# A change to a kernel

A Trainium2 kernel in raw Bass. Each change is traced through the code before it is run; then its result is given, and at the end why.

## The inputs

From the reference program:

~~~python
D_MODEL = 1024
BATCH = 1
SEQ = 256
DEPTH = 1
DEC_BATCH = 8
DEC_SEQ = 8
PAST_LEN = 1024
PAGE_SIZE = 128
HEAD_DIM = 64
N_FOX_HEADS = 8
N_MOBA_HEADS = 8
FOX_WIDTH = N_FOX_HEADS * HEAD_DIM
MOBA_WIDTH = N_MOBA_HEADS * HEAD_DIM
IN_WIDTH = 3 * FOX_WIDTH + N_FOX_HEADS + 3 * MOBA_WIDTH
FOX_QBLOCK = 128
MOBA_BLOCK = 256
MOBA_TOPK = 3
MOBA_QCHUNK = 16
T5_BUCKETS = 32
T5_MAX_DIST = 128
N_GROUPS = 4
EXPERTS_PER_GROUP = 8
N_EXPERTS = N_GROUPS * EXPERTS_PER_GROUP
TOPK_IN_GROUP = 2
D_EXPERT = D_MODEL // 4
MOE_ROW_BLOCK = 128
RMS_EPS = 1e-6
kernel_name = 'hymba_fox_moba_hmoe_decode_step'
~~~

The reference program's inputs, by name, type and shape:

~~~text
x_prompt: float32 [1, 256, 1024]
x_sample: float32 [8, 8, 1024]
cache_fox_k: float32 [1, 80, 128, 8, 64]
cache_fox_v: float32 [1, 80, 128, 8, 64]
cache_fox_logf: float32 [1, 80, 128, 8]
cache_moba_k: float32 [1, 80, 128, 8, 64]
cache_moba_v: float32 [1, 80, 128, 8, 64]
page_table: int32 [8, 8]
c_prompt: float32 [1, 1024]
c_sample: float32 [8, 1024]
w_ada: float32 [1, 1024, 6144]
b_ada: float32 [1, 6144]
g_attn: float32 [1, 1024]
w_in: float32 [1, 1024, 3080]
b_forget: float32 [1, 8]
g_out_fox: float32 [1, 512]
g_out_moba: float32 [1, 512]
t5_bias: float32 [32, 8]
w_out: float32 [1, 1024, 1024]
g_ffn: float32 [1, 1024]
w_router_group: float32 [1, 1024, 4]
b_router_group: float32 [1, 4]
w_router_expert: float32 [1, 1024, 32]
b_router_expert: float32 [1, 32]
w1: float32 [1, 32, 1024, 256]
w3: float32 [1, 32, 1024, 256]
w2: float32 [1, 32, 256, 1024]
g_final: float32 [1024]
~~~

## The kernel

This version passes the check below. Parts that the changes do not touch are left out, as marked.

~~~python
from contextlib import ExitStack
import numpy as np
import concourse.bass as bass
from concourse import mybir
F32 = mybir.dt.float32
I32 = mybir.dt.int32
U32 = mybir.dt.uint32
ALU = mybir.AluOpType
ACT = mybir.ActivationFunctionType
AX = mybir.AxisListType
P = 128
D = 1024
KC = D // P
NP = 256
NB = 8
# ... lines 16 to 25 left out
NSEQ = NB + 1
# ... lines 27 to 37 left out
MOD_SHIFT1, MOD_SCALE1, MOD_GATE1, MOD_SHIFT2, MOD_SCALE2, MOD_GATE2 = range(6)
CONST = {}
_at = 0
for _n, _w in [("ident", P), ("ones", P), ("pick", P), ("pick_own", P), ("causal", 2 * P), ("before", P),
# ... lines 42 to 53 left out
def make_constants():
# ... lines 55 to 59 left out
    put("ident", k == m)
# ... lines 61 to 89 left out
def make_sequence_onehot():
    seq = np.concatenate([np.zeros(NP, int), 1 + np.arange(NS) // NQ])
    return (np.arange(NSEQ)[:, None] == seq[None, :]).astype(np.float32)
def trunk_kernel(nc, ins, outs):
# ... lines 94 to 104 left out
    with ExitStack() as ctx:
        def sb(name, shape, dt=F32):
            return ctx.enter_context(nc.sbuf_tensor(name, shape, dt))
# ... lines 108 to 113 left out
        ring = sb("ring", [P, RS * SLOT])
# ... lines 115 to 117 left out
        work = sb("work", [P, 19456])
        early = work[:, 13824:13824 + NEARLY]
        xh = sb("xh", [P, 2 * KC * NT])
# ... lines 121 to 129 left out
        cst = sb("cst", [P, NCONST])
# ... lines 131 to 133 left out
        ident, ones = const("ident"), const("ones")
        modT = sb("modT", [P, 6 * KC, NSEQ])
        parT = sb("parT", [P, 72])
        wfg = sb("wfg", [P, KC, H])
        wr = sb("wr", [P, KC, NG + NE])
        brow = sb("brow", [P, NG + NE])
        bfg = sb("bfg", [H, 1])
        t5 = sb("t5", [BUCKETS, H])
        t5_far = sb("t5_far", [P, H])
        rstd = sb("rstd", [P, NT])
        lfT = sb("lfT", [H, NT])
        lft = sb("lft", [P, 3, H])
        tables = sb("tables", [P, NB * PAGES], I32)
        table = tables[0:1, :]
        page_no = sb("page_no", [P, 1], I32)
        v_row = sb("v_row", [P, 2 * NB], I32)
        def region(a, n):
            return work[:, a:a + n]
# ... lines 152 to 155 left out
        kt = [region(at, 4096).rearrange("p (c n) -> p c n", c=PC) for at in (10240, 1024)]
# ... lines 157 to 160 left out
        moba_tab = region(14336, H * NP).rearrange("p (h t) -> p h t", h=H)
        p_nat = region(14336, D + NS)
        p_turn = region(15424, D).rearrange("p (q t m) -> p q t m", q=2, t=4)
        p_own = work[0:NS, 16448:16448 + P]
        o_nat = region(16576, 2 * P)
        pick_b = [region(16832 + 256 * i, P) for i in range(2)]
        pick_own_b = [work[0:NS, 16960 + 256 * i:16960 + 256 * i + P] for i in range(2)]
        fox_tab0 = region(16384, H * P).rearrange("p (h t) -> p h t", h=H)
        logf_raw = region(16384, 512)
        logf_tb = region(16896, 512)
        logf_pages = region(5120, PAGE * H)
        logf_turned = region(5120 + PAGE * H, PAGE * H)
        suffix = region(17408, 512)
        near = work[64:, 17920:17920 + P + NQ]
# ... lines 175 to 181 stand in the diff
        par_row = work[0:72, 8832:8832 + P]
        dist_oh = work[0:BUCKETS, 3 * D:3 * D + REV + FWD]
        sq1 = region(0, KC * NT).rearrange("p (k t) -> p k t", k=KC)
        sq = region(14336, KC * NT).rearrange("p (k t) -> p k t", k=KC)
        h_sort = region(0, KC * SORTED).rearrange("p (k t) -> p k t", k=KC)
        h_tok = region(5632, 3 * D).rearrange("p (t d) -> p t d", t=3)
        h_rows = region(5632, ASSIGN // P * D).rearrange("p (j d) -> p j d", j=ASSIGN // P)
        x_tok2 = region(11264, 3 * D).rearrange("p (t d) -> p t d", t=3)
        y_st = region(14336, D).rearrange("p (a n) -> p a n", a=2)
        h_cur = region(16384, 2 * KC * BLK).rearrange("p (a k t) -> p a k t", a=2, k=KC)
        g_tok = xh[:, 0:3 * D].rearrange("p (t d) -> p t d", t=3)
        g2_row = work[0:NSEQ, 17408:17408 + D]
        seq_oh = work[0:NSEQ, 18432:18432 + NT]
        gfin = region(9728, D)
        y_a = region(0, 3 * D).rearrange("p (t d) -> p t d", t=3)
# ... lines 197 to 203 stand in the diff
        max5, pen5, bias5, sum5 = [stat[:, 12 + 5 * i:17 + 5 * i] for i in range(4)]
        low1, drop1, top1, inv1 = [stat[:, 32 + i:33 + i] for i in range(4)]
        tab_sum = stat[:, 36:40]
        lg = small[:, 0:108].rearrange("p (t n) -> p t n", t=3)
        rt = sb("rt", [P, 254])
        pr_m = rt[:, 0:8].rearrange("p (a n) -> p a n", a=4)
        pr_l = rt[:, 8:16].rearrange("p (a n) -> p a n", a=4)
        pr_p = [(pr_s[:, 0, 0:P], pr_s[:, 0, P:]), (pr_s[:, 1, 0:P], pr_s[:, 1, P:]),
                (small[:, 256:256 + P], small[:, 256 + P:640]), (p_half[:, 0:P], rstd[:, 0:2 * P])]
        g8 = rt[:, 0:24].rearrange("p (t n) -> p t n", t=3)
        gm8 = rt[:, 24:48].rearrange("p (t n) -> p t n", t=3)
        e8 = rt[:, 48:72].rearrange("p (t n) -> p t n", t=3)
        em8 = rt[:, 72:96].rearrange("p (t n) -> p t n", t=3)
        gidf = rt[:, 96:120].rearrange("p (t n) -> p t n", t=3)
# ... lines 218 to 227 left out
        gi8 = sb("gi8", [P, 3, 8], U32)
        ei8 = sb("ei8", [P, 3, 8], U32)
        posu = sb("posu", [P, 6], U32)
        y_row = sb("y_row", [P, NE], U32)
        slotu = sb("slotu", [P, 6], U32)
        sel_e = small[:, 108:204].rearrange("p (t n) -> p t n", t=3)
        A = region(16064, 192).rearrange("p (a t n) -> p a t n", a=2, t=3)
        Asum = small[:, 204:300].rearrange("p (t n) -> p t n", t=3)
        rank = small[:, 300:396].rearrange("p (t n) -> p t n", t=3)
        tmp3 = small[:, 396:492].rearrange("p (t n) -> p t n", t=3)
        place_m = small[:, 492:588].rearrange("p (t n) -> p t n", t=3)
# ... lines 239 to 249 left out
        sq_early = [region(17408, NP), region(17408 + NP, NP), small[:, 0:NP], small[:, NP:2 * NP]]
        root_load = small[:, 639:640]
# ... lines 252 to 257 left out
        start_i = sb("start_i", [1, NE], I32)
        ov_i = sb("ov_i", [1, 2 * MAXOV], I32)
        nov_i = sb("nov_i", [1, 1], I32)
        assert MAXOV == 9
        ps = [ctx.enter_context(nc.psum_tensor(f"ps{i}", [P, 512], F32)) for i in range(8)]
# ... lines 263 to 272 left out
        names = """fin_x fin_scaled v_row pool_set page_in c_exp ada_half ada_row mod_tp head_tp head_ev x_tp
            x_ev_a x_ev_v sq_done ssq_done var_done sqrt_done mod_ev h_done fg_mm fg_v fg_a proj_mm proj_a
            proj_v ktok_tp ktok_ev out_fox out_moba lf_tp lf_ev f_ready f_dma t5_mm t5_ev w_dma tab_dma
            near_in tab_mm tab_rows logf_in logf_pre suf_mm suf_done pr_smm pr_max pr_exp pr_norm pr_tp
            pr_pt pr_pv pr_out o_init q_zero q_set kt_tp kt_a kt_v pick_set cb_mm cb_done s_mm bias_set
# ... lines 278 to 282 left out
        S = {n: sem(n) for n in names}
# ... lines 284 to 288 left out
            return (e, 1) if e <= ES else ((e - ES - 1) % ES, (e - ES - 1) // ES + 2)
        def place_in_turn(turn, k):
            return (k + 1) % ES, turn + 2 + (k + 1) // ES
        PROJ = ([(True, 2, j * P, j) for j in range(8)]
                + [(False, 3, 0, (0, t)) for t in range(3)] + [(True, 3, W + j * P, 8 + j) for j in range(4)]
                + [(True, 4, j * P, 12 + j) for j in range(4)] + [(False, 4, W, (1, t)) for t in range(3)])
        def proj_evac(r):
            transposed, _, _, d = PROJ[r]
            if transposed:
                return qkT[:, d, :], ps[r % 4][:, 0:NT], HD ** -0.5 if d // 4 % 2 == 0 else 1.0
            g, t = d
            n = TILES[t][1]
            return v_tok[0:n, g, t, :], ps[r % 4][0:n, :], 1.0
        def tok_evac(r):
# ... lines 303 to 308 stand in the diff
        WIN_SLOT = {2: 0, 3: 1, 4: 2}
        WIN_IN = {2: 1, 3: 4, 4: 2}
        def key_evac(p, j):
            g, c, q = j // 8, j % 8 // 2, j % 2
            return (kt[g][:, c, 512 * q:512 * q + 512].rearrange("p (a t x) -> p t a x", a=2, t=4),
                    ps[4 + j % 4][:, :].rearrange("p (t a x) -> p t a x", a=2, t=4))
        OUT_ROUNDS = ([(m, 0, NP) for m in range(4)] + [(m, 0, NT) for m in range(4, KC)]
                      + [(m, NP, NT) for m in range(4)])
        OUT_BANK = [4, 5, 6, 7, 2, 3, 4, 5, 6, 7, 2, 3]
        KEY_BANK = [5, 5, 5, 6, 4, 6]
        @block.sync
        def _(sp):
            sp.dma_start(c_row[0:1, :], c_prompt).then_inc(c_in, 16)
            sp.dma_start(c_row[1:NSEQ, :], c_sample).then_inc(c_in, 16)
# ... lines 323 to 513 left out
        def _(act):
            act.dma_start(x_tok[:, 0:2, :], x_prompt[0].rearrange("(t p) d -> p t d", p=P)).then_inc(x_in, 16)
            act.dma_start(x_tok[0:NS, 2, :], x_sample.rearrange("b i d -> (b i) d")).then_inc(x_in, 16)
            at = 0
            for v, n in ((b_ada, 48), (g_attn, 8), (g_ffn, 8), (g_out_fox, 4), (g_out_moba, 4)):
                act.dma_start(par_row[at:at + n, :], v[0].rearrange("(a p) -> a p", p=P)).then_inc(par_in, 16)
                at += n
            act.wait_ge(S["head_tp"], 1)
            nc.scalar.activation(c_sig, ps[4][:, 0:KC * NSEQ], ACT.Exp, scale=-1.0).then_inc(S["c_exp"], 1)
            for k in range(0, KC, 2):
                act.wait_ge(S["x_tp"], k + 1)
                nc.scalar.copy(xT[:, k, :], ps[k % 4][:, 0:NT]).then_inc(S["x_ev_a"], 1)
            for k in range(KC):
                act.wait_ge(*((S["x_ev_a"], k // 2 + 1) if k % 2 == 0 else (S["x_ev_v"], k // 2 + 1)))
                if k == 0:
                    act.wait_ge(S["head_ev"], 2)
# ... lines 530 to 538 stand in the diff
            ada_evac(0)
            ada_evac(1)
            def proj_round(r):
                act.wait_ge(S["proj_mm"], r + 1)
                dst, src, scale = proj_evac(r)
                nc.scalar.activation(dst, src, ACT.Copy, scale=scale).then_inc(S["proj_a"], 1)
            def value_rows_out(g):
                vp, vs, done = ((o_fv_p, o_fv_s, S["out_fox"]), (o_mv_p, o_mv_s, S["out_moba"]))[g]
                vpv = vp[0, 0].rearrange("(t p) h d -> p t (h d)", p=P)
                for t in range(2):
                    act.dma_start(vpv[:, t, :], v_tok[:, g, t, :]).then_inc(done, 16)
                act.dma_start(vs[0].rearrange("b i h d -> (b i) (h d)"), v_tok[0:NS, g, 2, :]).then_inc(done, 16)
            def key_rows_out(g):
                kp, ks_, done = ((o_fk_p, o_fk_s, S["out_fox"]), (o_mk_p, o_mk_s, S["out_moba"]))[g]
# ... lines 553 to 558 left out
            def set_queries(g):
                act.wait_ge(S["q_zero"], g + 1)
                for r in range(2):
                    rows = slice(64 * r, 64 * r + 64)
                    at = 16 * g + 8 * r
                    last = nc.scalar.copy(q_blk[rows, g, :, :, at:at + 8],
# ... lines 565 to 576 left out
            act.wait_ge(S["logf_pre"], 1)
            proj_round(8)
            ada_evac(2)
            proj_round(10)
            act.wait_ge(S["proj_v"], 5)
            act.wait_ge(S["proj_a"], 6)
            value_rows_out(0)
            act.wait_ge(S["f_dma"], 16)
            act.dma_start(fox_tab, scr_f.partition_broadcast(P)).then_inc(S["tab_dma"], 16)
            act.wait_ge(S["lf_ev"], 1)
            act.dma_start(o_fl_p[0, 0].rearrange("(t p) h -> p t h", p=P), lft[:, 0:2, :]).then_inc(S["out_fox"], 16)
            act.dma_start(o_fl_s[0].rearrange("b i h -> (b i) h"), lft[0:NS, 2, :]).then_inc(S["out_fox"], 16)
            proj_round(12)
            key_rows_out(0)
# ... lines 591 to 600 stand in the diff
            value_rows_out(1)
            key_rows_out(1)
            def prompt_turned(n):
                act.wait_ge(S["pr_tp"], n + 1)
                if n >= 2:
                    act.wait_ge(S["pr_pv"], n // 2)
                nc.scalar.copy(pr_pt[:, n % 2, :], ps[4 + n % 2][:, 0:384]).then_inc(S["pr_pt"], 1)
            def prompt_exp(n):
                act.wait_ge(S["pr_max"], 3 * (n + 1))
                for j in range(2):
                    nc.scalar.activation(pr_p[n % 4][j], pr_p[n % 4][j], ACT.Exp,
                                         bias=pr_m[:, n % 4, j:j + 1], accum_out=pr_l[:, n % 4, j:j + 1]
                                         ).then_inc(S["pr_exp"], 1)
            for p in range(9):
# ... lines 615 to 620 stand in the diff
                if p == 5:
                    set_queries(1)
                    nc.scalar.copy(k_own[:, 0:PC, :], qkT[:, PC:2 * PC, NP:])
                    nc.scalar.copy(k_own[:, PC:, :], qkT[:, 3 * PC:4 * PC, NP:]).then_inc(S["q_set"], 1)
            def pick(p):
                nc.scalar.activation(pick_b[p % 2], const("pick"), ACT.Copy, scale=const("of_seq")[:, p:p + 1])
                nc.scalar.activation(pick_own_b[p % 2], const("pick_own", NS), ACT.Copy,
                                     scale=const("of_seq_own", NS)[:, p:p + 1]).then_inc(S["pick_set"], 1)
            def turned_keys(p, j0, j1):
                for j in range(j0, j1, 2):
                    act.wait_ge(S["kt_tp"], 16 * p + j + 1)
                    dst, src = key_evac(p, j)
                    nc.scalar.copy(dst, src).then_inc(S["kt_a"], 1)
            def pair_exp(p):
                act.wait_ge(S["bias_set"], p + 1)
                for n in range(4):
                    q, a = n // 2, n % 2
                    nc.scalar.activation(
                        p_nat[:, 512 * q:512 * q + 512].rearrange("p (t a x) -> p a t x", a=2, t=4)[:, a],
                        ps[q][:, 256 * a:256 * a + 256].rearrange("p (t x) -> p t x", t=4), ACT.Exp,
                        bias=bias5[:, n:n + 1], accum_out=sum5[:, n:n + 1])
                nc.scalar.activation(p_nat[:, D:], ps[2][:, 0:NS], ACT.Exp, bias=bias5[:, 4:5],
                                     accum_out=sum5[:, 4:5]).then_inc(S["p_exp"], 1)
            def pair_turned(p):
                for q in range(2):
                    act.wait_ge(S["p_tp"], 3 * p + q + 1)
                    nc.scalar.copy(p_turn[:, q], ps[6 + q][:, :].rearrange("p (t m) -> p t m", t=4)
                                   ).then_inc(S["p_ev"], 1)
                act.wait_ge(S["p_tp"], 3 * p + 3)
# ... lines 650 to 655 stand in the diff
                    nc.scalar.activation(sq_early[j], oT[:, g * PC + j, 0:NP], ACT.Square).then_inc(S["osq"], 1)
            def prompt_roots():
                for g in range(2):
                    act.wait_ge(S["var_done"], 2 + g)
                    nc.scalar.activation(mr_p[g], mr_p[g], ACT.Sqrt).then_inc(S["sqrt_done"], 1)
            pick(0)
            turned_keys(0, 0, 16)
            pick(1)
            turned_keys(1, 0, 8)
            pair_exp(0)
            turned_keys(1, 8, 16)
            for p in range(NB):
                if 0 < p < NB - 1:
                    turned_keys(p + 1, 0, 16)
# ... lines 670 to 695 left out
            for k in range(KC):
                act.wait_ge(S["h2_normed"], k + 1)
                a, b = [modT[:, m * KC + k, 0:1] for m in (MOD_SCALE2, MOD_SHIFT2)]
                nc.scalar.activation(hT[:, k, 0:NP], hT[:, k, 0:NP], ACT.Identity, scale=a, bias=b
                                     ).then_inc(S["h2_prompt"], 1)
            for r in range(12):
                act.wait_ge(S["htok_tp"], r + 1)
                dst, src = tok_evac(r)
                nc.scalar.copy(dst, src).then_inc(S["htok_ev"], 1)
# ... lines 705 to 709 left out
            for hf in range(2):
                nc.scalar.copy(g2_row[:, 512 * hf:512 * hf + 512], ps[6 + hf][0:NSEQ, :]).then_inc(S["g2_ev"], 1)
            def gate_rows(r):
                act.wait_ge(S["gt_mm"], r + 1)
                t, hf = r // 2, r % 2
                n = TILES[t][1]
                nc.scalar.copy(g_tok[0:n, t, 512 * hf:512 * hf + 512], ps[4 + r % 2][0:n, :]).then_inc(S["gt_ev"], 1)
            for r in range(6):
                gate_rows(r)
            for j in range(ASSIGN // P):
                act.wait_ge(S["sort_tp"], 2 * j + 1)
                nc.scalar.copy(h_sort[:, 0:4, j * P:(j + 1) * P],
# ... lines 722 to 728 left out
            def block_turned(e, par):
                act.wait_ge(S["hid_tp"], e + 1)
                nc.scalar.copy(hid_t[:, par, :, :], ps[6][:, 0:P].rearrange("p (f t) -> p f t", f=FC)
                               ).then_inc(S["hid_t"], 1)
            def block_y_act(par, before, k, used):
# ... lines 734 to 736 left out
                nc.scalar.copy(y_st[0:BLK, par, :], ps[2 + par][0:BLK, :]).then_inc(S["y_ev_a"], 1)
            def store_overflow(i):
                act.wait_ge(S["y_ev_a"], i + NE + 1)
                act.wait_ge(S["y_ev_v"], i + NE + 1)
                for hf in range(2):
                    act.dma_start(scr_y[bass.ds(i * BLK + ASSIGN, BLK), 512 * hf:512 * hf + 512],
                                  y_st[BLK * hf:BLK * hf + BLK, 0, :]).then_inc(S["y_dma0"], 16)
# ... lines 744 to 762 left out
            with act.If(nov > 0):
                with act.Fori(0, nov) as i:
# ... lines 765 to 768 left out
                    nc.scalar.copy(y_st[0:BLK, 0, :], ps[2][0:BLK, :]).then_inc(S["y_ev_a"], 1)
# ... lines 770 to 797 left out
        def _(v):
# ... lines 799 to 809 left out
            tt(silu_cT, ps[4][:, 0:KC * NSEQ].rearrange("p (k s) -> p k s", k=KC),
# ... lines 811 to 821 left out
                rms[0] += 1
                v.wait_ge(S["sqrt_done"], rms[0])
                link(nc.vector.reciprocal(dst, dst))
            def normed(dst, src):
                return tt(dst, src, rstd[:].unsqueeze(1).broadcast_to([P, KC, NT]), ALU.mult)
            def modulate_sample(x, m_scale, m_shift):
                sv = x[:, :, NP:].rearrange("p k (b i) -> p k b i", b=NB)
                a = modT[:, m_scale * KC:(m_scale + 1) * KC, :]
                s = modT[:, m_shift * KC:(m_shift + 1) * KC, :]
                link(tt(sv, sv, a[:, :, 1:].unsqueeze(3).broadcast_to([P, KC, NB, NQ]), ALU.mult))
                return tt(sv, sv, s[:, :, 1:].unsqueeze(3).broadcast_to([P, KC, NB, NQ]), ALU.add)
            v.wait_ge(S["ssq_done"], 1)
            inv_rms(rstd[:], ps[5][:, 0:NT], D)
            v.wait_ge(S["x_ev_a"], 4)
# ... lines 836 to 843 stand in the diff
                a = modT[:, m * KC:(m + 1) * KC, :]
                link(stt(a, a, 1.0, parT[:, at:at + KC].unsqueeze(2).broadcast_to([P, KC, NSEQ]), ALU.add, ALU.mult))
            for m in range(2):
                mod_add(m)
            v.wait_ge(S["mod_ev"], 2)
            mod_gain(MOD_SCALE1, 48)
            modulate_sample(hT, MOD_SCALE1, MOD_SHIFT1)
            for k in range(KC):
                a, b = [modT[:, m * KC + k, 0:1] for m in (MOD_SCALE1, MOD_SHIFT1)]
                ts(hT[:, k, 0:NP], hT[:, k, 0:NP], a, b, ALU.mult, ALU.add).then_inc(S["h_done"], 1)
            v.wait_ge(cst_in, 16)
            v.wait_ge(table_in, 16)
            for a in range(4):
                rows = slice(32 * a, 32 * a + 32)
                ts(v_row[rows, :], tables[rows, :].rearrange("p (g a) -> p g a", a=4)[:, :, a], float(PAGE // 4),
                   const("lane")[rows, :], ALU.mult, ALU.add).then_inc(S["v_row"], 1)
            def proj_round(r):
                v.wait_ge(S["proj_mm"], r + 1)
                dst, src, scale = proj_evac(r)
                ts(dst, src, scale, None, ALU.mult).then_inc(S["proj_v"], 1)
# ... lines 864 to 895 left out
            tv = small[:, 0:128].rearrange("p (c h) -> p c h", c=16)
# ... lines 897 to 900 left out
            link(nc.vector.memset(small[:, 128:256], 0.0))
            link(tt(tv, uv[:, :, 0, :], lv[:, :, 0, :], ALU.add))
            nc.vector.tensor_copy(small[:, 128:256].rearrange("p (b q h) -> p b q h", b=NB, q=2)[:, :, 0],
# ... lines 904 to 912 left out
            mod_add(2)
# ... lines 914 to 917 left out
            nc.vector.tensor_copy(lft[0:NS, 2, :], ps[4][0:NS, 256 + 2 * H:256 + 3 * H]).then_inc(S["lf_ev"], 1)
            key_rows(2)
            proj_round(13)
            v.wait_ge(S["suf_mm"], 1)
            for q in range(2):
                last = nc.vector.tensor_copy(
                    suffix[:, 256 * q:256 * q + 256].rearrange("p (t b h) -> p b t h", t=4, b=NB),
                    ps[5][:, :].rearrange("p (b q t h) -> p q b t h", b=NB, q=2, t=4)[:, q])
            last.then_inc(S["suf_done"], 1)
            mod_add(3)
            proj_round(15)
            v.wait_ge(S["tab_dma"], 16)
            link(tt(fox_tab0, const("causal")[:, P:].unsqueeze(1).broadcast_to([P, H, P]), fox_tab[:, :, 0:P],
# ... lines 931 to 939 stand in the diff
            nc.vector.tensor_copy(tab[64:, 768:D].rearrange("p (t a x) -> p a t x", t=4, a=2)[:, 1],
                                  near[:, 0:P].rearrange("p (x t) -> p t x", t=4))
            nc.vector.tensor_copy(tab[64:, D:].rearrange("p (b j) -> p b j", b=NB),
                                  near[:, P:].unsqueeze(1).broadcast_to([64, NB, NQ]))
            v.wait_ge(S["tab_mm"], 1)
            for q in range(2):
                nc.vector.tensor_copy(tab[0:64, 512 * q:512 * q + 512].rearrange("p (a t x) -> p t a x", a=2, t=4),
                                      ps[5 + 2 * q][0:64, :].rearrange("p (t a x) -> p t a x", a=2, t=4)
                                      ).then_inc(S["tab_rows"], 1)
# ... lines 949 to 955 stand in the diff
            v.wait_ge(S["w_dma"], 16 * 5)
            def prompt_max(n):
                tab = (fox_tab, moba_tab)[n // H][:, n % H, :]
                tab0 = fox_tab0[:, n, :] if n < H else tab[:, P:]
                v.wait_ge(S["pr_smm"], n // 2 + 1)
                if n >= 4:
                    v.wait_ge(S["pr_tp"], n - 3)
                bank = ps[2 * (n // 2 % 2) + n % 2]
                for j, (a, b, bias) in enumerate(((0, P, tab0), (P, 3 * P, tab))):
                    nc.vector.tensor_tensor_reduce(pr_p[n % 4][j], bank[:, a:b], bias, 1.0, NEG,
                                                   ALU.add, ALU.max, pr_m[:, n % 4, j:j + 1]
                                                   ).then_inc(S["pr_max"], 1)
                v.wait_ge(S["pr_max"], 3 * n + 2)
# ... lines 969 to 974 left out
            def prompt_out(p):
                v.wait_ge(S["pr_pv"], p + 1)
                nc.vector.tensor_copy(oT[:, p, 0:NP], ps[6 + p % 2][:, 0:NP]).then_inc(S["pr_out"], 1)
# ... lines 978 to 988 left out
            v.wait_ge(S["tab_rows"], 3)
            nc.vector.tensor_reduce(tab_sum, tab[:, 0:D].rearrange("p (n x) -> p n x", n=4), AX.X, ALU.add
                                    ).then_inc(S["tab_rows"], 1)
# ... lines 992 to 1019 left out
                if p:
                    v.wait_ge(S["o_set"], p)
                link(nc.vector.reduce_sum(inv1, sum5, AX.X))
                link(nc.vector.reciprocal(inv1, inv1))
            def pair_scaled(p):
                v.wait_ge(S["v_done"], p + 1)
                if p:
                    v.wait_ge(S["o_tp"], p)
                ts(o_nat, ps[3][:, 0:2 * P], inv1, None, ALU.mult).then_inc(S["o_set"], 1)
            def pair_output(p):
                v.wait_ge(S["o_tp"], p + 1)
                o = ps[3][:, 2 * P:].rearrange("p (e c g r i) -> p e c g r i", e=2, c=PC, g=2, r=2)
                for g in range(2):
                    for r in range(2):
# ... lines 1034 to 1039 stand in the diff
                if p + 1 < NB:
                    turned_keys(p + 1)
                pair_sums(p)
                if p:
                    pair_output(p - 1)
                if p == 3:
                    for g in range(2):
                        v.wait_ge(S["sqrt_done"], 2 + g)
                        link(nc.vector.reciprocal(mr_p[g], mr_p[g]))
                if p == 4:
                    for k in range(KC):
                        stt(oT[:, k, 0:NP], oT[:, k, 0:NP], parT[:, 64 + k:65 + k], mr_p[k // PC], ALU.mult, ALU.mult
                            ).then_inc(S["on_done"], 1)
                if p + 1 < NB:
# ... lines 1054 to 1071 left out
            def out_round(r):
                m, t0, t1 = OUT_ROUNDS[r]
                v.wait_ge(S["wo_mm"], r + 1)
                bank = ps[OUT_BANK[r]]
                if t1 == NT:
                    link(tt(so.rearrange("p (b i) -> p b i", b=NB),
                            bank[:, NP - t0:NT - t0].rearrange("p (b i) -> p b i", b=NB),
                            gate[:, m, 1:].unsqueeze(2).broadcast_to([P, NB, NQ]), ALU.mult))
                    last = tt(xT[:, m, NP:], xT[:, m, NP:], so, ALU.add)
                if t0 == 0:
                    if t1 == NT:
                        link(last)
                    last = stt(xT[:, m, 0:NP], bank[:, 0:NP], gate[:, m, 0:1], xT[:, m, 0:NP], ALU.mult, ALU.add)
# ... lines 1085 to 1106 left out
            modulate_sample(hT, MOD_SCALE2, MOD_SHIFT2).then_inc(S["h2_normed"], 1)
# ... lines 1108 to 1254 left out
        def _(pe):
            mm, tp = nc.tensor.matmul, nc.tensor.transpose
            pe.wait_ge(cst_in, 16)
            pe.wait_ge(c_in, 32)
            for k in range(KC):
                last = tp(ps[4][:, k * NSEQ:(k + 1) * NSEQ], c_row[:, k * P:(k + 1) * P],
                          const("ident", NSEQ)[:, 0:NSEQ])
            last.then_inc(S["head_tp"], 1)
            pe.wait_ge(x_in, 32)
            for k in range(KC):
                if k >= 4:
                    pe.wait_ge(S["x_ev_a" if k % 2 == 0 else "x_ev_v"], (k - 4) // 2 + 1)
                for t, (t0, n) in enumerate(TILES):
                    last = tp(ps[k % 4][:, t0:t0 + n], x_tok[0:n, t, k * P:(k + 1) * P], const("ident", n)[:, 0:n])
                last.then_inc(S["x_tp"], 1)
            def sum_squares(bank, src, chunks, sig, base, done, freed=None):
                for j, k in enumerate(chunks):
                    pe.wait_ge(sig, base + k + 1)
                    last = mm(ps[bank][:, 0:NT], ones, src[:, k, :], start=(j == 0), stop=(j == len(chunks) - 1))
                    if j == 0 and freed is not None:
                        last.then_inc(freed, 1)
                last.then_inc(done, 1)
            def ada_mm(m):
                if m == 1:
# ... lines 1279 to 1286 stand in the diff
                for k in range(KC):
                    if m == 1 and k == 4:
                        pe.wait_ge(ring_in[ADA_SLOT[m]], 16 * ADA_IN[m])
                    for strip in range(4):
                        last = mm(ps[6 + m % 2][32 * strip:32 * strip + NSEQ, 0:256], silu_cT[:, k, :],
                                  wv[:, k, 256 * strip:256 * strip + 256], start=(k == 0), stop=(k == KC - 1))
                last.then_inc(ring_free[ADA_SLOT[m]], 1)
            def ada_tp(m):
                pe.wait_ge(S["ada_row"], m + 1)
                if m >= 1:
                    pe.wait_ge(S["mod_ev"], m)
                if m == 2:
# ... lines 1299 to 1308 stand in the diff
            pe.wait_ge(S["head_ev"], 2)
            sum_squares(5, sq1, range(KC), S["sq_done"], 0, S["ssq_done"])
            pe.wait_ge(S["o_init"], 1)
            ada_mm(0)
            ada_tp(0)
            ada_mm(1)
            ada_tp(1)
            def forget_gate():
                pe.wait_ge(head_in, 16 * 4)
                for k in range(KC):
                    last = mm(ps[4][0:H, 0:NT], wfg[:, k, :], hT[:, k, :], start=(k == 0), stop=(k == KC - 1))
                last.then_inc(S["fg_mm"], 1)
                mm(ps[7][0:H, 0:REV + FWD], t5[:], dist_oh, start=True, stop=True).then_inc(S["t5_mm"], 1)
            def key_rows(r):
                g, t = r // 3, r % 3
                t0, n = TILES[t]
                if r == 0:
                    pe.wait_ge(S["proj_a"], 4)
                    pe.wait_ge(S["proj_v"], 4)
# ... lines 1328 to 1336 stand in the diff
                    last = tp(ps[KEY_BANK[r]][0:n, c * P:(c + 1) * P], qkT[:, 8 * g + 4 + c, t0:t0 + n], ident)
                    if r == 5 and c == 0:
                        last.then_inc(ring_free[2], 1)
                last.then_inc(S["ktok_tp"], 1)
            def forget_rows():
                pe.wait_ge(S["f_ready"], 2)
                pe.wait_ge(S["mod_ev"], 3)
                for t, (t0, n) in enumerate(TILES):
                    last = tp(ps[4][0:n, 256 + t * H:256 + (t + 1) * H], lfT[:, t0:t0 + n],
                              const("ident", H)[:, 0:H])
                last.then_inc(S["lf_tp"], 1)
            def page_suffix():
                pe.wait_ge(S["ktok_ev"], 3)
                pe.wait_ge(S["logf_pre"], 1)
                pe.wait_ge(small_in, 16 * 6)
                tsum = small[:, 0:128].rearrange("p (c h) -> p c h", c=16)
                later = small[:, 128:256].rearrange("p (c h) -> p c h", c=16)
                bank = ps[5][:, :].rearrange("p (c t h) -> p c t h", c=16, t=4)
                mm(ps[5][:, :], ident, logf_tb, start=True, stop=False)
                mm(bank, const("suf_lo"), tsum.unsqueeze(2).broadcast_to([P, 16, 4, H]), start=False, stop=False)
                mm(bank, const("suf_page"), tsum.unsqueeze(2).broadcast_to([P, 16, 4, H]), start=False, stop=False)
                mm(bank, ones, later.unsqueeze(2).broadcast_to([P, 16, 4, H]), start=False, stop=True
# ... lines 1359 to 1369 stand in the diff
                                  suffix[:, 256 * q + 64 * t:256 * q + 64 * t + 64], ident)
                last.then_inc(S["tab_mm"], 1)
            def proj_round(r):
                transposed, item, col, d = PROJ[r]
                at = WIN_SLOT[item]
                if r in (0, 8, 15):
                    pe.wait_ge(ring_in[at], 16 * WIN_IN[item])
                if r >= 4:
                    pe.wait_ge(S["proj_a" if r % 2 == 0 else "proj_v"], (r - 4) // 2 + 1)
                wv = slot[at].rearrange("p (k e) -> p k e", k=KC)
                for k in range(KC):
                    if r == 0:
                        pe.wait_ge(S["h_done"], k + 1)
# ... lines 1383 to 1397 left out
            key_rows(0)
            proj_round(9)
            ada_mm(2)
            proj_round(10)
            key_rows(1)
            proj_round(11)
            ada_tp(2)
            forget_rows()
            key_rows(2)
            proj_round(12)
            ada_mm(3)
            proj_round(13)
            page_suffix()
# ... lines 1411 to 1427 stand in the diff
            def prompt_scores(p):
                if p >= 2:
                    pe.wait_ge(S["pr_max"], 3 * (2 * p - 3) + 2)
                else:
                    pe.wait_ge(S["tab_rows"], 3)
                c = 8 * (p // 4) + p % 4
                for q0, q1 in ((0, P), (P, NP)):
                    for r in range(2):
                        rows = slice(64 * r, 64 * r + 64)
                        last = mm(ps[2 * (p % 2) + r][:, q0:q0 + q1], qkT[rows, c, q0:q1], qkT[rows, c + 4, 0:q1],
                                  start=True, stop=True)
                last.then_inc(S["pr_smm"], 1)
            def prompt_transpose(n):
                pe.wait_ge(S["pr_norm"], n + 1)
                if n >= 2:
                    pe.wait_ge(S["pr_pt"], n - 1)
                a, b = pr_p[n % 4]
                for j, part in enumerate((a, b[:, 0:P], b[:, P:])):
                    last = tp(ps[4 + n % 2][:, j * P:(j + 1) * P], part, ident)
                last.then_inc(S["pr_tp"], 1)
            def prompt_pv(p):
# ... lines 1449 to 1454 stand in the diff
                        col = (2 * (p % 4) + r) * HD
                        last = mm(o[64 * r:64 * r + 64, q0:q1], v_tok[:, g, t, col:col + HD],
                                  pr_pt[:, r, at:at + P], start=(at < NP), stop=(at != P))
                last.then_inc(S["pr_pv"], 1)
            pe.wait_ge(S["proj_a"], 11)
            pe.wait_ge(S["proj_v"], 11)
            pe.wait_ge(S["ktok_ev"], 6)
            prompt_scores(0)
            for p in range(8 + 2):
                if p < 7:
# ... lines 1465 to 1470 stand in the diff
            def turn_keys(p):
                for g in range(2):
                    pe.wait_ge(k_in[g], 16 * 2 * (p + 1))
                    kd = slot[0][:, 4096 * g:4096 * g + 4096].rearrange("p (q t n) -> p q t n", q=2, t=4)
                    for k in range(8):
                        c, q = k // 2, k % 2
                        j = 8 * g + k
                        if j == 1 and 2 <= p < 4:
                            pe.wait_ge(S["var_done"], p)
                        if j >= 4:
                            pe.wait_ge(S["kt_v" if j % 2 else "kt_a"], 8 * p + (j - 4) // 2 + 1)
                        for t in range(4):
                            last = tp(ps[4 + k % 4][:, t * P:(t + 1) * P], kd[:, q, t, c * P:(c + 1) * P], ident)
# ... lines 1484 to 1504 left out
            def turn_pair(p):
# ... lines 1506 to 1508 left out
                for q in range(2):
                    for t in range(4):
                        last = tp(ps[6 + q][:, t * P:(t + 1) * P], p_nat[:, 512 * q + P * t:512 * q + P * t + P], ident)
                    last.then_inc(S["p_tp"], 1)
                tp(ps[4][0:NS, 0:P], p_nat[:, D:], ident).then_inc(S["p_tp"], 1)
# ... lines 1514 to 1528 left out
                              p_own[:, 32 * c:32 * c + 32], v_tok[0:NS, :, 2, c * P:(c + 1) * P],
                              start=False, stop=True)
                last.then_inc(S["v_done"], 1)
            def turn_output(p):
                pe.wait_ge(S["o_set"], p + 1)
                for g in range(2):
                    last = tp(ps[3][:, 2 * P + g * P:2 * P + (g + 1) * P], o_nat[:, g * P:(g + 1) * P], ident)
                last.then_inc(S["o_tp"], 1)
            def prompt_square_sums(g):
                pe.wait_ge(S["osq"], 4 * g + 4)
                for j in range(PC):
                    last = mm(ps[5][:, 0:NP], ones, sq_early[j], start=(j == 0), stop=(j == PC - 1))
                last.then_inc(S["ossq"], 1)
            pe.wait_ge(S["pr_out"], 8)
# ... lines 1543 to 1548 stand in the diff
            pair_scores(0)
            for p in range(NB):
                if p + 1 < NB:
                    turn_keys(p + 1)
                if p:
                    turn_output(p - 1)
                if p + 1 < NB:
                    pair_scores(p + 1)
                if p < 2:
                    prompt_square_sums(p)
                turn_pair(p)
                pair_values(p)
            turn_output(NB - 1)
            pe.wait_ge(S["wo_in"], 16)
# ... lines 1563 to 1595 left out
            def tok_turn(r):
                src = (xT, hT)[r // 6]
                t, hf = r % 6 // 2, r % 2
# ... lines 1599 to 1601 left out
                for c in range(4):
                    last = tp(ps[4 + r % 4][0:n, c * P:(c + 1) * P], src[:, 4 * hf + c, t0:t0 + n], ident)
# ... lines 1604 to 1627 left out
            for k in range(KC):
                last = tp(ps[6 + k // 4][0:NSEQ, k % 4 * P:(k % 4 + 1) * P], gate2[:, k, :], ident)
# ... lines 1630 to 1632 left out
            def gate_rows(r):
                t, hf = r // 2, r % 2
# ... lines 1635 to 1637 left out
                mm(ps[4 + r % 2][0:n, :], seq_oh[:, t0:t0 + n], g2_row[:, 512 * hf:512 * hf + 512],
# ... lines 1639 to 1641 left out
            for j in range(ASSIGN // P):
# ... lines 1643 to 1646 left out
                for hf in range(2):
                    for k in range(4):
                        last = tp(ps[2 * (j % 2) + hf][:, k * P:(k + 1) * P],
                                  h_rows[:, j].rearrange("p (n k) -> p k n", k=KC)[:, 4 * hf + k], ident)
# ... lines 1651 to 1659 left out
            def block_turn(par):
                tp(ps[6][:, 0:P], hid[:, par, :], ident).then_inc(S["hid_tp"], 1)
            def block_out(k, par, freed):
                for f in range(FC):
                    for hf in range(2):
                        last = mm(ps[2 + par][BLK * hf:BLK * hf + BLK, :], hid_t[:, par, f, :],
                                  w2_of[k][:, f, 512 * hf:512 * hf + 512], start=(f == 0), stop=(f == FC - 1))
# ... lines 1667 to 1736 left out
~~~

## The check

Each version is built for the chip and then run in the instruction-level simulator with its race detector on. The run must end, and the outputs must be finite and agree with the reference within bounds. A version can fail by a data race, a semaphore race, a deadlock, NaN or inf, wrong values, a read of memory that it has not written, or a refusal by the build. The simulator fills memory that was never written with NaN and refuses most reads of bytes that still belong to an earlier tile.

## Change 1, to the kernel above

~~~diff
--- before.py
+++ after.py
@@ -175,7 +175,7 @@
         lft_rep = work[0:NS, 18056:18056 + NB * H]
         tab = region(18368, D + NS)
         x_tok = region(10240, 3 * D).rearrange("p (t d) -> p t d", t=3)
-        ada_row = [region(12800 + 256 * i, 256) for i in range(2)]
+        ada_row = [region(at, 256) for at in (12800, 13056, 12800, 13056, 17408, 17664)]
         az, ez = work[0:H, 13312:13312 + NT], work[0:H, 8192:8192 + NT]
         f_cum = az[:, 0:NP]
         c_row = work[0:NSEQ, 0:D]
@@ -197,7 +197,7 @@
         y_b3 = [region(3072, D), region(4096, D), region(17408, D)]
         small = sb("small", [P, 640])
         c_sig = small[:, 480:480 + KC * NSEQ]
-        silu_cT = small[:, 560:560 + KC * NSEQ].rearrange("p (k s) -> p k s", k=KC)
+        silu_cT = sb("silu_cT", [P, KC * NSEQ])[:].rearrange("p (k s) -> p k s", k=KC)
         p_half = sb("p_half", [P, 224])
         stat = p_half[:, 128:]
         gate4, tie4, gate_bias = stat[:, 0:4], stat[:, 4:8], stat[:, 8:12]
@@ -303,6 +303,7 @@
             t, hf = r % 6 // 2, r % 2
             n = TILES[t][1]
             return (x_tok2, h_tok)[r // 6][0:n, t, 512 * hf:512 * hf + 512], ps[4 + r % 4][0:n, :]
+        LATE_ADA = {3: 4, 4: 5}
         ADA_SLOT = [1, 2, 0, 0, 0, 1]
         ADA_FREE = [1, 1, 2, 3, 4, 3]
         ADA_IN = [2, 1, 2, 3, 4, 5]
@@ -530,9 +531,11 @@
                 nc.scalar.activation(sq1[:, k, :], xT[:, k, :], ACT.Square).then_inc(S["sq_done"], 1)
             def ada_evac(m):
                 act.wait_ge(ring_free[ADA_SLOT[m]], ADA_FREE[m])
-                if m >= 2:
+                if m in (2, 3):
                     act.wait_ge(S["mod_tp"], m - 1)
-                nc.scalar.copy(ada_row[m % 2], ps[6 + m % 2][:, 0:256]).then_inc(S["ada_row"], 1)
+                if m == 4:
+                    act.wait_ge(S["tab_rows"], 3)
+                nc.scalar.copy(ada_row[m], ps[6 + m % 2][:, 0:256]).then_inc(S["ada_row"], 1)
             act.wait_ge(S["var_done"], 1)
             nc.scalar.activation(rstd[:], rstd[:], ACT.Sqrt).then_inc(S["sqrt_done"], 1)
             act.wait_ge(S["x_tp"], KC)
@@ -591,10 +594,8 @@
             ada_evac(3)
             proj_round(14)
             set_queries(0).then_inc(S["q_set"], 1)
-            ada_evac(4)
             proj_round(16)
             proj_round(18)
-            ada_evac(5)
             proj_round(20)
             act.wait_ge(S["proj_v"], 11)
             act.wait_ge(S["proj_a"], 11)
@@ -615,6 +616,8 @@
                 for n in (2 * p, 2 * p + 1):
                     if p < 8:
                         prompt_exp(n)
+                if p in LATE_ADA:
+                    ada_evac(LATE_ADA[p])
                 for n in (2 * p - 2, 2 * p - 1):
                     if p >= 1:
                         prompt_turned(n)
@@ -650,6 +653,7 @@
                 nc.scalar.copy(p_own, ps[4][0:NS, 0:P]).then_inc(S["p_ev"], 1)
             def prompt_squares(g):
                 act.wait_ge(S["pr_out"], 8)
+                act.wait_ge(S["mod_tp"], 6)
                 if g:
                     act.wait_ge(S["ossq"], g)
                 for j in range(PC):
@@ -836,8 +840,9 @@
             link(normed(hT, xT))
             def mod_add(m):
                 v.wait_ge(S["mod_tp"], m + 1)
+                bank = ps[3 if m >= 4 else 4]
                 tt(modT[:, KC * m:KC * m + KC, :].rearrange("p (s h) q -> p h s q", h=2),
-                   ps[4][:, 0:256].rearrange("p (h s q) -> p h s q", h=2, s=4)[:, :, :, 0:NSEQ],
+                   bank[:, 0:256].rearrange("p (h s q) -> p h s q", h=2, s=4)[:, :, :, 0:NSEQ],
                    parT[:, KC * m:KC * m + KC].rearrange("p (s h) -> p h s", h=2).unsqueeze(3)
                    .broadcast_to([P, 2, 4, NSEQ]), ALU.add).then_inc(S["mod_ev"], 1)
             def mod_gain(m, at):
@@ -931,9 +936,6 @@
                     ALU.subtract))
             link(tt(fox_tab, const("causal").unsqueeze(1).broadcast_to([P, H, NP]), fox_tab, ALU.subtract))
             proj_round(17)
-            mod_add(4)
-            v.wait_ge(S["mod_ev"], 5)
-            mod_gain(MOD_SCALE2, 56)
             proj_round(19)
             v.wait_ge(S["near_in"], 16 * H)
             link(nc.vector.tensor_copy(tab[64:, 0:D], near[:, 0:1].broadcast_to([64, D])))
@@ -949,7 +951,6 @@
             nc.vector.tensor_copy(tab[0:64, D:], ps[4][0:64, 256:256 + NS]).then_inc(S["tab_rows"], 1)
             v.wait_ge(S["out_fox"], 16 * 8)
             key_rows(3)
-            mod_add(5)
             key_rows(4)
             proj_round(21)
             key_rows(5)
@@ -1034,6 +1035,10 @@
                         rows = slice(64 * r, 64 * r + 64)
                         nc.vector.tensor_copy(oT[rows, 4 * g:4 * g + 4, NP + NQ * p:NP + NQ * p + NQ],
                                               o[rows, g, :, g, r, :]).then_inc(S["o_done"], 1)
+            for m in (4, 5):
+                mod_add(m)
+            v.wait_ge(S["mod_ev"], 6)
+            mod_gain(MOD_SCALE2, 56)
             turned_keys(0)
             pair_bias(0)
             for p in range(NB):
@@ -1279,8 +1284,10 @@
                     pe.wait_ge(S["ada_half"], 16)
                 else:
                     pe.wait_ge(ring_in[ADA_SLOT[m]], 16 * ADA_IN[m])
-                if m >= 2:
+                if m in (2, 3):
                     pe.wait_ge(S["ada_row"], m - 1)
+                if m >= 4:
+                    pe.wait_ge(S["pr_out"], m - 3)
                 if m == 3:
                     pe.wait_ge(S["t5_ev"], 3)
                 wv = slot[ADA_SLOT[m]].rearrange("p (k e) -> p k e", k=KC)
@@ -1299,10 +1306,8 @@
                     pe.wait_ge(S["fg_v"], 1)
                 if m == 3:
                     pe.wait_ge(S["lf_ev"], 1)
-                if m == 5:
-                    pe.wait_ge(S["tab_rows"], 3)
                 for hf in range(2):
-                    last = tp(ps[4][:, hf * P:(hf + 1) * P], ada_row[m % 2][:, hf * P:(hf + 1) * P], ident)
+                    last = tp(ps[3 if m >= 4 else 4][:, hf * P:(hf + 1) * P], ada_row[m][:, hf * P:(hf + 1) * P], ident)
                 last.then_inc(S["mod_tp"], 1)
             pe.wait_ge(par_in, 16 * 5)
             tp(ps[5][:, 0:72], par_row, const("ident", 72)[:, 0:72]).then_inc(S["head_tp"], 1)
@@ -1328,9 +1333,11 @@
                 elif r < 3:
                     pe.wait_ge(S["ktok_ev"], r)
                 elif r == 3:
-                    pe.wait_ge(S["ada_row"], 5)
+                    pe.wait_ge(S["ada_row"], 4)
+                    pe.wait_ge(S["proj_a"], 10)
+                    pe.wait_ge(S["proj_v"], 9)
                 elif r == 4:
-                    pe.wait_ge(S["mod_ev"], 6)
+                    pe.wait_ge(S["tab_rows"], 3)
                 else:
                     pe.wait_ge(S["ktok_ev"], 4)
                 for c in range(PC):
@@ -1359,11 +1366,11 @@
                    ).then_inc(S["suf_mm"], 1)
             def table_rows():
                 pe.wait_ge(S["lf_ev"], 1)
-                pe.wait_ge(S["mod_ev"], 5)
+                pe.wait_ge(S["mod_ev"], 4)
                 mm(ps[4][0:64, 256:256 + NS], lft_rep,
                    const("neg_prefix", NS), start=True, stop=True)
                 pe.wait_ge(S["suf_done"], 1)
-                pe.wait_ge(S["ada_row"], 6)
+                pe.wait_ge(S["ada_row"], 4)
                 for q in range(2):
                     for t in range(4):
                         last = tp(ps[5 + 2 * q][0:64, t * P:(t + 1) * P],
@@ -1411,17 +1418,13 @@
             proj_round(14)
             ada_tp(3)
             proj_round(15)
-            ada_mm(4)
             proj_round(16)
             proj_round(17)
-            ada_tp(4)
             proj_round(18)
-            ada_mm(5)
             proj_round(19)
             table_rows()
             key_rows(3)
             proj_round(20)
-            ada_tp(5)
             key_rows(4)
             proj_round(21)
             key_rows(5)
@@ -1449,6 +1452,8 @@
                 pe.wait_ge(S["pr_pt"], 2 * p + 2)
                 if p >= 2:
                     pe.wait_ge(S["pr_out"], p - 1)
+                if p in (2, 3):
+                    pe.wait_ge(S["ada_row"], p + 3)
                 o, g = ps[6 + p % 2], p // 4
                 for (q0, q1), t, at in (((0, P), 0, 0), ((P, NP), 0, P), ((P, NP), 1, NP)):
                     for r in range(2):
@@ -1465,6 +1470,8 @@
                     prompt_scores(p + 1)
                 if p >= 2:
                     prompt_pv(p - 2)
+                if p in (3, 4):
+                    ada_mm(p + 1)
                 if 1 <= p < 9:
                     prompt_transpose(2 * p - 2)
                     prompt_transpose(2 * p - 1)
@@ -1543,6 +1550,8 @@
             pe.wait_ge(S["pick_set"], 1)
             pe.wait_ge(S["tab_rows"], 4)
             mm(ps[2][:, 64:68], pick_b[0], tab_sum, start=True, stop=True).then_inc(S["cb_mm"], 1)
+            for m in (4, 5):
+                ada_tp(m)
             pe.wait_ge(S["q_set"], 2)
             turn_keys(0)
             pe.wait_ge(S["cb_done"], 1)
~~~

### Trace

1. Hunks in order.
- `ada_row` becomes six entries; 4 and 5 move to work 17408 and 17664.
- `silu_cT` leaves small 560:632 for its own [P, 72] tensor.
- `LATE_ADA = {3: 4, 4: 5}` is new.
- `ada_evac`: mod_tp wait for m 2, 3 only; m 4 waits `tab_rows` 3.
- ACT: `ada_evac(4)`, `(5)` go from projections to prompt trips 3, 4.
- `prompt_squares` waits `mod_tp` 6.
- DVE: `mod_add` 4, 5 read ps[3] and move, with `mod_gain`, to before `turned_keys(0)`.
- PE: `ada_mm` 4, 5 wait `pr_out` 1, 2; `ada_tp` 4, 5 write ps[3].
- `key_rows` 3, 4 and `table_rows` change waits.
- `prompt_pv` 2, 3 wait `ada_row` 5, 6; `ada_mm` 4, 5 run at PE trips 3, 4; `ada_tp` follows cb_mm.

2. `ada_row` 4 and 5 span 17408..17920, exactly `suffix`. Can ACT overwrite it while PE still transposes it? `table_rows` reads suffix and ends with `tab_mm`; DVE waits `tab_mm` 1, then raises tab_rows to 3. `act.wait_ge(S["tab_rows"], 3)` precedes the entry 4 write, and entry 5 follows it in ACT's queue. Neighbours: `fox_tab0` is 16384..17408, `near` begins at 17920, `tab` at 18368. `moba_tab` ends at 16384. Placements of `pr_s` and `pr_pt` are left out.

3. The same bytes are `sq_early[0]` and `[1]`, written by ACT squares. PE reads entries 4 and 5 in `ada_tp`, each raising mod_tp by one; six in all. `act.wait_ge(S["mod_tp"], 6)` places the squares after both reads.

4. `silu_cT`: why could it not stay? `pr_p[2]` covers small 256:640 and DVE writes it at n = 2, before `ada_mm(4)`. The separate tensor removes that clobber. It is written under the new name by `tt(silu_cT, ...)` and the first PE use follows `head_ev` 2. Growth is 72*4 = 288 bytes per partition; the total cannot be formed, since ring and cst sizes are left out.

5. Banks in the prompt loop. `ada_mm(4)` writes ps[6]; `ada_mm(5)` writes ps[7].
- PE trip 2: pv(0) writes ps[6]. Trip 3: scores(4), pv(1) in ps[7], then `ada_mm(4)` waits pr_out 1, so pv(0) is evacuated.
- Trip 4: pv(2) wants ps[6], waits ada_row 5, so the ACT copy is done. Then `ada_mm(5)` waits pr_out 2, covering pv(1) in ps[7].
- Trip 5: pv(3) waits ada_row 6. Trip 9: pv(7) has only its usual pr_out wait.
Earlier ps[6] users, key rows 3 and 5, are covered by `ktok_ev` 6 before the loop.

6. ACT copies all 128 partitions of ps[6], although strips write only 9 of each 32. The other rows hold pv(0) values in columns 0:256, all written and finite. They transpose into columns that `[:, :, :, 0:NSEQ]` drops. `start=(k == 0)` clears the bits per bank and quadrant, as the Trainium skill's PSUM page states; each strip is its own quadrant, so the strips do not clear each other.

7. Is there a cycle? ACT trip 3 does exp 6, 7, then `ada_evac(4)`, which waits ring_free[0] 4 from PE trip 3. PE before that: scores(4) needs pr_max 3*5+2 = 17, from n = 5; pv(1) needs pr_pt 4, from ACT trip 2; `ada_mm(4)` needs pr_out 1. DVE's loop order is left out. `prompt_max(6)` needs pr_tp 3, from PE trip 2, so prompt_out(0) is reachable by DVE trip 3. Norm 6 and 7 need exps that ACT issues before the evac. Only an output delayed past `prompt_max(8)`, which needs pr_tp 5 after `ada_mm(4)`, would close a cycle. The PE loop lags pv by two trips, so an output lag of two or three is safe. Trip 4 repeats this with pr_out 2.

8. Ring counts. Slot 0 frees: window 2, ada 2, ada 3, ada 4, so 4 still fits `ADA_FREE[4]`. Slot 1: ada 0, window 3, ada 5, so 3. Order is unchanged, only later. The sync and Pool issue lines are left out; whether some early-needed DMA queues behind a ring_free[0] 4 wait does not show.

9. `key_rows(3)`: `KEY_BANK[3]` is 6, whose last ada user is now m = 2, so ada_row 4 suffices. It reads qkT 12..15, rounds 15 to 18. Round 18 is ACT's tenth, round 17 DVE's ninth; the new `proj_a` 10 and `proj_v` 9 match exactly and replace the ordering formerly carried by ada_row 6 and mod_ev 5.

10. `key_rows(4)` writes ps[4]; its last reader is the copy of columns 256:320 that raises tab_rows to 3, and that wait is there. `key_rows(5)` keeps `ktok_ev` 4 for ps[6].

11. `table_rows`: ps[4] was last read by `mod_add(3)`, mod_ev 4. ps[5] is released by `suf_done`; ps[7] by ada_row 4. `lft_rep`'s writer is left out; no write of it is printed between lf_ev and the removed `mod_add(4)`, so the lower mod_ev count loses nothing visible.

12. ps[3] after the loop. Its last user is scores(7), read by `prompt_max(15)`; `pe.wait_ge(S["pr_out"], 8)` comes later through norm, transpose and pv. `ada_tp(4)` writes, `mod_add(4)` reads, `ada_tp(5)` waits mod_ev 5. Could pair_values(0) overwrite `mod_add(5)`'s source? It needs p_turn from ACT, which needs p_exp, which needs `bias_set` 1. DVE issues `pair_bias(0)` after `v.wait_ge(S["mod_ev"], 6)`, so the read has completed. That closes the bank conflict too.

13. DVE blocks on mod_tp 5, 6 before `turned_keys(0)`; PE's `ada_tp` precedes `turn_keys(0)` and needs only ada_row 6 and mod_ev, all earlier or matched. ACT meanwhile waits kt_tp, holding nothing PE needs there. `mod_gain(MOD_SCALE2, 56)` still runs once, after the add; its readers come after h2_normed. The PE wait on mod_ev 6 is gone, yet gate2's transpose follows o_set, which DVE raises after that wait.

14. Weighing: every moved access has a matching wait with correct counts. The riskiest new access is `ada_row[4]` over suffix and later sq_early, closed by tab_rows 3 and mod_tp 6; next is ps[3], closed by mod_ev 6. Residual doubt: unseen DMA order, unseen regions, and 288 bytes of space. The forecast is a pass.

Verdict before the run: it passes the check (chance of passing: 82 in 100).

### Result

The version passed the check. It also gave the right result on a Trainium2 chip.

## Why change 1 passed

A near version failed with a data race:

~~~text
RaceCondition: Single-core race (core 0)
READ(small) without proper synchronization with prior op WRITE(small) which is Activation instruction #74, but this READ is only synchronized with Activation instructions through #72.
Prior Instruction I-1337 : ACT Activation out=[dt.float32@small_set+384:[[640, 128], [1, 256]], dt.float32@rt_set+13:[[254, 128], [1, 1]]] in=[dt.float32@small_set+384:[[640, 128], [1, 256]], dt.float32@rt_set+5:[[254, 128], [1, 1]], 1, 0] func=ActivationFunctionType.Exp  update:S[pr_exp]++1
[cut]
~~~

From that version to this one:

~~~diff
--- before.py
+++ after.py
@@ -198,5 +198,5 @@
         small = sb("small", [P, 640])
         c_sig = small[:, 480:480 + KC * NSEQ]
-        silu_cT = small[:, 560:560 + KC * NSEQ].rearrange("p (k s) -> p k s", k=KC)
+        silu_cT = sb("silu_cT", [P, KC * NSEQ])[:].rearrange("p (k s) -> p k s", k=KC)
         p_half = sb("p_half", [P, 224])
         stat = p_half[:, 128:]
~~~

The easiest place to break was the `silu_cT` operand of the moved `ada_mm(4)` and `ada_mm(5)`. In the near version it lay in `small[:, 560:560 + KC * NSEQ]`, elements 560 to 631. `pr_p[2]` includes `small[:, 256 + P:640]`, elements 384 to 639, so it covers all of it. `prompt_max` writes that buffer for n = 2, 6, 10, 14 and `prompt_exp` rewrites it.

The message fits. The prior write is an Exp over `small` +384, 256 wide, with bias `rt` +5 and accumulator `rt` +13, which are `pr_m` and `pr_l` for n % 4 = 2, j = 1. The reader is cut off; likely it is an `ada_mm` matmul reading `silu_cT`, and n is likely 6, since `prompt_transpose` has tied PE to n = 2 before `ada_mm(4)`.

A wait alone would not have restored the operand, because `prompt_max(2)` had already overwritten it (values not run).

The deciding rule comes from the code: an operand written before the prompt loop, whose read moves into it, must not share bytes with a buffer that the loop writes before that read. `sb("silu_cT", [P, KC * NSEQ])` meets it. The old kernel was safe because all `ada_mm` calls preceded `prompt_scores(0)`. The other moves keep their own waits, among them `act.wait_ge(S["tab_rows"], 3)` and `act.wait_ge(S["mod_tp"], 6)`.

The trace in hindsight. The forecast was right. Step 4 decided it: "pr_p[2] covers small 256:640" is the near version's fault, and its 72 × 4 = 288 bytes recount.

Step 13 has false words: "its readers come after h2_normed". The DVE call `modulate_sample(hT, MOD_SCALE2, MOD_SHIFT2).then_inc(S["h2_normed"], 1)` reads the gain and itself raises that semaphore; it follows `mod_gain` in DVE's program, and only the ACT reads wait for it.

Steps 7, 8, 11, 12 and 13 rest partly on left-out lines: the DVE prompt loop, the DMA queues, the writer of `lft_rep`, the waits in `turn_pair` and the `gate2` order. The passing run settles the doubts on space, DMA order and deadlock for the simulator, and the chip run gave the right result.

To carry over. When work is moved later into a loop, check each operand it reads, not only its outputs and banks, against every buffer that the loop writes in the same bytes; a view cut from a shared scratch tensor may be dead by then.
